# A change to a kernel

A Trainium2 kernel in raw Bass. Each change is traced through the code before it is run; then its result is given, and at the end why.

## The inputs

From the reference program:

~~~python
D_MODEL = 1024
BATCH = 1
SEQ = 512
DEPTH = 2
HEAD_DIM = 64
SCALE = HEAD_DIM ** -0.5
ROPE_THETA = 10000.0
NORM_EPS = 1e-5
BAND = 128
A_HEADS = 8
A_KV_HEADS = 2
A_GROUP = A_HEADS // A_KV_HEADS
CMP_BLOCK = 32
CMP_STRIDE = 16
CMP_HIDDEN = 256
SEL_BLOCK = 64
SEL_TOPK = 16
NSA_WINDOW = 512
NSA_QBLOCK = 64
N_BRANCH = 3
B_HEADS = 8
B_KV_HEADS = 2
B_GROUP = B_HEADS // B_KV_HEADS
B_WINDOW = 128
C_HEADS = 16
C_PATTERNS = ((128, 1), (512, 4), (2048, 16))
A_Q = A_HEADS * HEAD_DIM
A_KV = A_KV_HEADS * HEAD_DIM
A_GATES = A_HEADS * N_BRANCH
B_Q = B_HEADS * HEAD_DIM
B_KV = B_KV_HEADS * HEAD_DIM
EVEN_IN = A_Q + 6 * A_KV + A_GATES + B_Q + 2 * B_KV
EVEN_MIX = A_Q + B_Q
ODD_IN = 3 * C_HEADS * HEAD_DIM
ODD_MIX = C_HEADS * HEAD_DIM
FFN_HIDDEN = -(-8 * D_MODEL // (3 * 256)) * 256
N_EVEN = (DEPTH + 1) // 2
N_ODD = DEPTH // 2
N_EVEN_2 = (DEPTH + 1) // 2
N_ODD_2 = DEPTH // 2
EPS = 1e-6
NEG_INF = -1e30
Q_BLOCK = 128
FOX_WIDTH = D_MODEL // 2
FOX_HEAD_DIM = 64
def setup_inputs(seed=0):
    out = dict(first_inputs(seed))
    for name, value in second_inputs(seed + 1).items():
        if name != "x":
            out[name + "_2"] = value
    return out
def setup_inputs(seed=0):
    import zlib
    import numpy as np
    out = dict(_drawn_inputs(seed))
    spreads = {}
    factors = {'attn_norm': 3.366,
     'cmp_pe_k': 8.0,
     'cmp_pe_v': 5.282,
     'sinks': 5.37,
     'g_mix_post_2': 2.758,
     'g_cross_pre_2': 3.58,
     'g_cross_post_2': 3.038,
     'g_ffn_pre_2': 2.822,
     'g_ffn_post_2': 4.235,
     'c_conv_b_2': 4.156,
     'c_b_a_2': 54.064,
     'c_b_i_2': 23.384}
    for name, (base, spread) in spreads.items():
        noise = np.random.default_rng([zlib.crc32(name.encode()), seed]).standard_normal(out[name].shape)
        drawn = base * np.exp(spread * noise) if base else spread * noise
        out[name] = __import__('jax').numpy.asarray(drawn.astype(out[name].dtype))
    for name, factor in factors.items():
        out[name] = (out[name] * factor).astype(out[name].dtype)
    return out
~~~

## The kernel

This version passes the check below. Parts that the changes do not touch are left out, as marked.

~~~python
from contextlib import ExitStack
import numpy as np
import concourse.bass as bass
from concourse import mybir
P = 128
D = 1024
KT = D // P
T = 512
TB = T // P
MEM = 256
MB = MEM // P
FF = 2816
FJ = FF // P
HD = 64
# ... lines 15 to 17 left out
CT = 8
CW = CT * P
RING = 4
LEAD = RING - 1
DN_CHUNKS = 3
# ... lines 23 to 29 stand in the diff
PROJ_REC = PROJ_AB + 21 + 8 + 8
LINEARS = [
    ("in_e", 17, 1), ("cmp", 8, 1), ("out_e", 8, 1), ("gu0", 2 * FJ, 1), ("dn0", KT, DN_CHUNKS),
    ("qkv", 24, 1), ("out_o", 8, 1), ("gu1", 2 * FJ, 1), ("dn1", KT, DN_CHUNKS),
# ... lines 34 to 39 left out
CHUNK0, BANK0 = {}, {}
_c = _g = 0
for _name, _m, _q in LINEARS:
    CHUNK0[_name], BANK0[_name] = _c, _g
# ... lines 44 to 47 left out
CMP_CHUNKS = 8
# ... lines 49 to 75 left out
for _name, _n in [(f"g_{n}", KT) for n in GAINS] + [
        ("sink", 8), ("pe", 32), ("w2v", 128), ("w2k", 256), ("abconv", 12), ("cconv", 32),
        ("cbias", 8), ("ba", 8), ("bi", 8), ("lam", 8), ("bf", 1)]:
    SMALL[_name] = slice(_at, _at + _n)
    _at += _n
N_SMALL = _at
# ... lines 82 to 92 stand in the diff
    def at(self, n):
        return n if self.i is None else self.i * self.per + (n - self.base)
    def next(self):
        self.n += 1
        return self.at(self.n)
    def enter(self, i, first, per):
        self.i, self.per, self.base, self.before = i, per, first * per, self.n
# ... lines 100 to 105 left out
def two_stacks(nc, x_in, mem_in, weights, small_in, tables_in, rope_in, cmpmask_in, sel_dram, out):
# ... lines 107 to 109 left out
    with ctx:
# ... lines 111 to 115 left out
        w_raw = sb("w_raw", [P, RING, CW])
        w_hi = sb("w_hi", [P, RING, CW], f32r)
        w_lo = sb("w_lo", [P, RING, CW], f32r)
# ... lines 119 to 126 left out
        acc = sb("acc", [P, T])
        tab = sb("tab", [P, T + 2 * P])
        ident = sb("ident", [P, P])
        ones = sb("ones", [P, P])
        tmpa = sb("tmpa", [P, 2, T])
# ... lines 132 to 142 left out
        y_dn = sb("y_dn", [P, KT, T])
# ... lines 144 to 150 left out
        hh = place("hh", [P, FJ, T], 0, f32r)
        hl = place("hl", [P, FJ, T], 44, f32r)
        z_c = place("z_c", [P, 2, T], 0)
# ... lines 154 to 161 left out
        blk = place("blk", [P, 16, 62], 59)
# ... lines 163 to 192 left out
        y_mid = place("y_mid", [P, KT, T], 48)
# ... lines 194 to 205 left out
        ps = ctx.enter_context(nc.psum_tensor("ps", [P, 8, T], f32))
        S_BANKS, PT_BANKS, MISC = (0, 1, 2), (3, 6), 7
        NORMED_BANKS, RSTD_BANK = (4, 5), 6
        IDLE_BANK = 6
# ... lines 210 to 212 left out
        chunk_done = sem("chunk_done")
        evac_done = sem("evac_done")
# ... lines 215 to 218 left out
        out_done = sem("out_done")
# ... lines 220 to 222 left out
        x_ready = sem("x_ready")
        xh_ready, sq_ready = sem("xh_ready"), sem("sq_ready")
        xl_ready = sem("xl_ready")
        acc_ready = sem("acc_ready")
        ss_done = sem("ss_done")
        last_sq, rows_set = sem("last_sq"), sem("rows_set")
        rows_ready, rstd_ready = sem("rows_ready"), sem("rstd_ready")
        half_done, half_added = sem("half_done"), sem("half_added")
        xa_ready, xa_high, xa_low = sem("xa_ready"), sem("xa_high"), sem("xa_low")
# ... lines 232 to 248 left out
        blk_copied, blk_added = sem("blk_copied"), sem("blk_added")
# ... lines 250 to 263 left out
        def gain(name, m):
            s = SMALL[f"g_{name}"].start + m
            return small[:, s:s + 1]
        def col(name, a, b=None):
            s = SMALL[name].start
            return small[:, s + a:s + (a + 1 if b is None else b)]
# ... lines 270 to 288 left out
        def tokens(t):
            return slice(t * P, (t + 1) * P)
        def half(h):
            return slice(h * HALF, (h + 1) * HALF)
        def halves_before(name):
            return 2 * KT * list(HALVED).index(name)
# ... lines 295 to 343 left out
        def steps_causal(q, k, v, halves, scale, banks, forget=False):
            def group(t, half):
                g = new_group(t, half)
                segs = []
                for i in range(4):
                    two, j = [], 4 * half + i
                    for b in range(2):
                        rows = slice(b * HD, (b + 1) * HD)
# ... lines 352 to 397 left out
        def _(sp):
# ... lines 399 to 410 left out
            sp.dma_start(ident[:], tables_in[:, 0:P]).then_inc(const_in, 16)
            load(3, 3)
            sp.dma_start(rope[:], rope_in).then_inc(const_in, 16)
            sp.dma_start(tab[:], tables_in[:, P:P + T + 2 * P]).then_inc(const_in, 16)
            with sp.Fori(1, N_CHUNKS // RING) as i:
                for u in range(RING):
                    sp.wait_ge(lo_ready, i * RING + (u + 1 - RING))
                    load(i * RING + u, u, i)
# ... lines 419 to 433 stand in the diff
                    pool.wait_ge(hi_ready, c + 1)
                    if c >= RING:
                        pool.wait_ge(chunk_done, c + 1 - RING)
# ... lines 437 to 441 left out
                if whole:
                    before = head // RING - 1
                    with pool.Fori(before, before + whole) as i:
                        for u in range(RING):
                            pool.wait_ge(hi_ready, i * RING + (u + 1 + RING))
                            pool.wait_ge(chunk_done, i * RING + (u + 1))
                            low(u)
                for c in range(head + whole * RING, b):
                    one(c)
# ... lines 451 to 458 stand in the diff
            pairs_seen = Seq()
# ... lines 460 to 492 left out
        def _(pe):
            xl_s, mixl, hl_s = Seq(), Seq(), Seq()
            accs, pairs_seen = Seq(), Seq()
            vtoks = Seq()
            mts, projs, rows_s = Seq(), Seq(), Seq()
            def keep_busy(n, bank):
                for _ in range(n):
                    nc.tensor.matmul(ps[:, bank, 0:2 * P], ones[:], rope[:, 0, 0:2 * P], start=True, stop=True)
            def product(dst, slot, tile, hi, lo, first, last):
                w = slice(tile * P, (tile + 1) * P)
# ... lines 503 to 509 stand in the diff
                    g = g0 + m
                    if i is not None:
                        pe.wait_ge(evac_done, i * RING + (g - 3))
                    elif g >= 4:
                        pe.wait_ge(evac_done, g - 3)
                    for k in range(n_k):
                        c = c0 + m * per_tile + k // CT
                        if k % CT == 0:
                            pe.wait_ge(lo_ready, chunk_at(c + 1, i, RING * per_tile))
                        if m == 0 and ready is not None and (i is None or after_first is None and name not in TOGETHER):
                            ready(k)
                        if k in hooks:
                            hooks[k]()
                        hi, lo = rhs(m, k)
                        last = product(ps[:, g % 4, 0:n], c % RING, k % CT, hi, lo, k == 0, k == n_k - 1)
                        if k % CT == CT - 1 or k == n_k - 1:
                            last.then_inc(chunk_done, 1)
# ... lines 527 to 537 left out
                def side_by_side_halves():
# ... lines 539 to 541 left out
                    for h, ms in ((0, (0, 1)), (0, (2,)), (1, (0, 1, 2))):
                        pe.wait_ge(lo_ready, c0 + ms[-1] + 1)
                        for k in range(n_k):
# ... lines 545 to 548 left out
                            for m in ms:
                                last = product(ps[:, (g0 + m) % 4, half(h)], (c0 + m) % RING, k,
                                               xh[:, k, half(h)], xl[:, k, half(h)], k == 0, k == n_k - 1)
                                if h == 1 and k == n_k - 1:
                                    last.then_inc(chunk_done, 1)
                whole = tiles // RING
                first = 0
                together = TOGETHER.get(name, 1)
                if together > 1:
                    if name in HALVED:
                        side_by_side_halves()
# ... lines 560 to 571 stand in the diff
                    first = 1
                if whole - first == 1:
                    for m in range(first * RING, whole * RING):
                        out_tile(m, None)
# ... lines 576 to 581 left out
            def x_tiles(m, k):
# ... lines 583 to 587 left out
            def mix_tile_ready(n):
                def ready(k):
# ... lines 590 to 598 left out
            def sum_squares_and_rows(n=T):
                sum_squares(n)
                for t in range(n // P):
                    last = nc.tensor.matmul(ps[:, IDLE_BANK, t:t + 1], acc[:, tokens(t)], ones[:, 0:1],
                                            start=t == 0, stop=t == n // P - 1)
                last.then_inc(ss_done, 1)
            def value_tokens(name, steps):
                c0, n_v = CHUNK0[name] + TILES[name], V_CHUNKS[name]
                for v in range(n_v):
                    h, c, slot = v // 4, v % 4, (c0 + v) % RING
# ... lines 609 to 629 left out
            def row_sums(between=None):
                accs.n += KT - 2
                rows_s.next()
                pe.wait_ge(acc_ready, accs.n)
                for t in range(TB):
                    nc.tensor.matmul(ps[:, MISC, t:t + 1], acc[:, tokens(t)], ones[:, 0:1], start=t == 0,
                                     stop=False)
                if between is not None:
                    keep_busy(2, between)
                pe.wait_ge(last_sq, rows_s.n)
                for t in range(TB):
                    last = nc.tensor.matmul(ps[:, MISC, t:t + 1], tmpa[:, 1, tokens(t)], ones[:, 0:1],
                                            start=False, stop=t == TB - 1)
                last.then_inc(ss_done, 1)
            def half_row_sums(h, bank):
                if h == 0:
                    accs.n += KT - 2
                    pe.wait_ge(acc_ready, accs.n)
                rows_s.next()
                pe.wait_ge(last_sq, rows_s.n)
                for t in range(TB // 2):
                    nc.tensor.matmul(ps[:, bank, t:t + 1], acc[:, tokens(h * TB // 2 + t)], ones[:, 0:1],
                                     start=t == 0, stop=False)
                for t in range(TB // 2):
                    last = nc.tensor.matmul(ps[:, bank, t:t + 1], tmpa[:, 1, tokens(h * TB // 2 + t)],
                                            ones[:, 0:1], start=False, stop=t == TB // 2 - 1)
                last.then_inc(ss_done, 1)
            def half_broadcast(h, bank):
                pe.wait_ge(rows_ready, rows_s.n)
                for t in range(TB // 2):
                    at = h * TB // 2 + t
                    last = nc.tensor.matmul(ps[:, bank, tokens(t)], stat[:, 2, at:at + 1].broadcast_to([P, P]),
                                            ident[:], start=True, stop=True)
                last.then_inc(rstd_ready, 1)
            def down_by_halves(name, ready):
                linear(name, FJ, lambda m, k: (hh[:, k, :], hl[:, k, :]), ready=ready, spared=1)
                c, g = CHUNK0[name] + DN_CHUNKS * (KT - 1), BANK0[name] + KT - 1
                hooks = {7: lambda: half_row_sums(0, MISC), 11: lambda: half_broadcast(0, MISC)}
                pe.wait_ge(evac_done, g - 3)
                for h, a, b in ((0, 0, CT), (1, 0, CT // 2), (0, CT, FJ), (1, CT // 2, FJ)):
                    dst = ps[:, g % 4 if h == 0 else HALF_BANK, 0:HALF]
                    for k in range(a, b):
                        if h == 0 and k % CT == 0:
                            pe.wait_ge(lo_ready, c + k // CT + 1)
                        if h == 1 and k in hooks:
                            hooks[k]()
                        last = product(dst, (c + k // CT) % RING, k % CT, hh[:, k, half(h)], hl[:, k, half(h)],
                                       k == 0, k == FJ - 1)
                        if h == 1 and (k % CT == CT - 1 or k == FJ - 1):
# ... lines 679 to 684 stand in the diff
                row_sums(bank if wait < 8 else None)
                keep_busy(2, bank)
                broadcast_rows()
                keep_busy(wait, bank)
            def broadcast_rows():
                pe.wait_ge(rows_ready, rows_s.n)
                for t in range(TB):
                    last = nc.tensor.matmul(ps[:, MISC, tokens(t)], stat[:, 2, t:t + 1].broadcast_to([P, P]),
                                            ident[:], start=True, stop=True)
                last.then_inc(rstd_ready, 1)
# ... lines 695 to 708 left out
            def attention(steps, hooks, last_of=None, begun=0):
                s0 = pairs_seen.n
                pairs_seen.n += len(steps)
                for s in range(begun, len(steps) + LAG):
# ... lines 713 to 716 left out
                    if TURN <= s < len(steps) + TURN:
                        for a in range(2):
# ... lines 719 to 722 left out
                            for sg in steps[s - TURN]:
                                for kb in range(sg["two"][a]["nk"] // P):
                                    first = sg["weights"].start + kb * P
# ... lines 726 to 858 left out
                    last = nc.tensor.matmul(ps[rows, g["bank"], tokens(j)], v_diag[:, a, j, :],
                                            pc_t[:, i % 2, a, :], start=False, stop=True)
# ... lines 861 to 890 left out
            def feed_forward(f):
                linear(f"gu{f}", KT, x_tiles, ready=x_tile_ready, after_first=sum_squares)
                hl_s.n += FJ
                def hidden_ready(k):
# ... lines 895 to 907 left out
            def memory_attention(e):
# ... lines 909 to 912 left out
                linear(name, KT, lambda m, k: (mem_h[:, k, :], mem_l[:, k, :]), n=MEM,
                       ready=kv_ready, after_first=sum_squares)
                projs.n += 8
                for v in range(V_CHUNKS[name]):
# ... lines 917 to 929 left out
                    last.then_inc(chunk_done, 1)
# ... lines 931 to 934 left out
                linear(f"xo{e}", KT, x_tiles, ready=mix_tile_ready(mts.n))
                norm_rows(f"gu{2 + e}")
                linear(f"gu{2 + e}", KT, x_tiles, ready=x_tile_ready)
# ... lines 938 to 949 stand in the diff
            pe.wait_ge(cum_ready, 2)
            value_tokens("ab_in", UF)
            attention(UF, {}, begun=BEGUN)
            def ab_ready(k):
                if k == 0:
                    keep_busy(2, IDLE_BANK)
# ... lines 956 to 963 stand in the diff
                before = g - 4
                if before < BANK0["rec"]:
# ... lines 966 to 993 left out
            linear("c_out", KT, lambda m, k: (y_h[:, k, :], y_l[:, k, :]),
                   ready=states_ready,
                   in_fourth={0: lambda: sum_squares_and_rows(MEM)})
# ... lines 997 to 1019 left out
        def _(act):
# ... lines 1021 to 1040 left out
            def publish_square(src, m):
                square(src, m).then_inc(xh_ready, 1)
            def square_row(src, m):
                if m >= 3:
                    act.wait_ge(acc_ready, n_.acc.n + m - 2)
                if m == KT - 1:
                    n_.acc.n += KT - 2
                    A(tmpa[:, 1], src, ACT.Square).then_inc(last_sq, 1)
                    return None
                return A(acc[:] if m == 0 else tmpa[:, m % 2], src, ACT.Square)
            def publish_first(m, gname):
                A(xh[:, m], x[:, m], ACT.Copy, scale=gain(gname, m)).then_inc(xh_ready, 1)
# ... lines 1053 to 1058 stand in the diff
            def root_rows():
                act.wait_ge(var_done, n_.var.next())
# ... lines 1061 to 1080 left out
            def exponential(steps, s0, s, a):
                n, slot = 2 * (s0 + s) + a, (s0 + s) % 4
# ... lines 1083 to 1160 left out
            def root_half(h):
                act.wait_ge(var_done, n_.var.next())
                A(stat[:, 1, 2 * h:2 * h + 2], stat[:, 1, 2 * h:2 * h + 2], ACT.Sqrt).then_inc(sd_done, 1)
            def halves_out(name, gname, squared):
                before, c0 = halves_before(name), CHUNK0[name]
                def high_half(h, m):
                    act.wait_ge(xa_ready, before + h * KT + m + 1)
                    A(xh[:, m, half(h)], x[:, m, half(h)], ACT.Copy, scale=gain(gname, m)).then_inc(xa_high, 1)
                high(c0)
                act.wait_ge(acc_ready, n_.acc.n + KT - 3)
                A(tmpa[:, 1, half(0)], squared(0), ACT.Square).then_inc(last_sq, 1)
                root_half(0)
                high(c0 + 1)
                high_half(0, 0)
                high_half(0, 1)
                high(c0 + 2)
                high_half(0, 2)
                A(tmpa[:, 1, half(1)], squared(1), ACT.Square).then_inc(last_sq, 1)
                n_.acc.n += KT - 2
                for m in range(3, KT):
                    high_half(0, m)
                    if m == 4:
                        root_half(1)
                high(c0 + 3)
                for m in range(KT):
                    high_half(1, m)
# ... lines 1187 to 1192 stand in the diff
                        high(CHUNK0[name] + n_k * m + q + LEAD)
                    if m == KT - 2:
                        load_root()
# ... lines 1196 to 1202 stand in the diff
                        square_row(ps[:, (BANK0[name] + m) % 4, :], m)
                root_rows()
# ... lines 1205 to 1207 left out
            for m in range(KT):
                act.wait_ge(x_in_sem[m // 2], 16)
                A(xh[:, m], x[:, m], ACT.Copy, scale=gain("attn0", m)).then_inc(xh_ready, 1)
# ... lines 1211 to 1214 left out
            for m in range(KT):
                if m >= 3:
                    act.wait_ge(acc_ready, m - 2)
                A(ps[:, FIRST_SUM, :] if m == 0 else tmpa[:, m % 2], x[:, m], ACT.Square).then_inc(first_sq, 1)
# ... lines 1219 to 1225 stand in the diff
                return A(dst[:, 8:16, h * 31:(h + 1) * 31], zv[:, :, 1:32, s], ACT.Copy)
            highs = FIRST_TILES + 2
            for m in range(TILES["in_e"]):
# ... lines 1229 to 1236 left out
                if m in (9, 13):
                    kv = (m - 9) // 4
                    act.wait_ge(chunk_done, cmp_chunk(4 * kv + 3) + 1)
# ... lines 1240 to 1260 stand in the diff
                    act.wait_ge(evac_done, g + 1)
# ... lines 1262 to 1308 left out
            for m in range(KT - 1):
# ... lines 1310 to 1313 left out
                act.wait_ge(evac_done, BANK0["dn1"] + m + 1)
                square_row(x[:, m], m).then_inc(xh_ready, 1)
            def squared_dn1(h):
                if h == 0:
                    act.wait_ge(half_added, 1)
                else:
# ... lines 1320 to 1331 stand in the diff
                if m >= 3:
                    act.wait_ge(acc_ready, n_.acc.n + m - 2)
                A(ps[:, MISC, :] if m == 0 else tmpa[:, m % 2], bank, ACT.Square)
                A(x[:, m], bank, ACT.Copy)
                A(xh[:, m], bank, ACT.Copy, scale=gain(name, m)).then_inc(xh_ready, 1)
                if m == KT - 1:
                    n_.acc.n += KT - 1
            def renormed_first(name, gname):
                high(CHUNK0[name] + LEAD)
                for m in range(KT):
                    act.wait_ge(x_ready, n_.x.next())
# ... lines 1343 to 1345 left out
            def publish_memory(e):
                act.wait_ge(mem_in_sem, 16 * (e + 1))
                for m in range(KT):
# ... lines 1349 to 1358 stand in the diff
                for m, g in steps(f"xkv{e}"):
# ... lines 1360 to 1376 left out
            for m, g in steps("ab_in"):
# ... lines 1378 to 1399 left out
            load_memory()
# ... lines 1401 to 1407 stand in the diff
            def copy_conv(m):
# ... lines 1409 to 1444 left out
            behind = {
# ... lines 1446 to 1455 left out
            for what in REC:
                high(REC_CHUNK[what] + LEAD)
                if what in behind:
                    behind[what]()
            load_memory()
# ... lines 1461 to 1466 stand in the diff
            V = nc.vector
# ... lines 1468 to 1499 left out
            def publish_square(m):
                dve.wait_ge(xh_ready, n_.xh.next())
                accumulate(m)
            def publish_first(m, gname):
                dve.wait_ge(xh_ready, n_.xh.next())
                V.scalar_tensor_tensor(out=xl[:, m], in0=x[:, m], scalar=gain(gname, m),
                                       in1=fp(xh)[:, m], op0=ALU.mult,
# ... lines 1507 to 1513 stand in the diff
                                ALU.add).then_inc(var_done, 1)
                dve.wait_ge(sd_done, n_.sd.next())
                link(V.reciprocal(dst[:, 0:n], tmpb[:, 0, 0:n]))
            def inverse_rms_columns(eps, n=TB):
                dve.wait_ge(ss_done, n_.ss.next())
                V.tensor_scalar(stat[:, 1, 0:n], ps[:, IDLE_BANK, 0:n], 1.0 / D, eps, ALU.mult,
                                ALU.add).then_inc(var_done, 1)
                dve.wait_ge(sd_done, n_.sd.next())
                return V.reciprocal(stat[:, 2, 0:n], stat[:, 1, 0:n])
            def inverse_rms_rows(eps):
                dve.wait_ge(ss_done, n_.ss.next())
                V.tensor_scalar(stat[:, 1], ps[:, MISC, 0:TB], 1.0 / D, eps, ALU.mult, ALU.add).then_inc(var_done, 1)
                dve.wait_ge(sd_done, n_.sd.next())
                V.reciprocal(stat[:, 2], stat[:, 1]).then_inc(rows_ready, 1)
                dve.wait_ge(rstd_ready, n_.rows.next())
# ... lines 1529 to 1556 left out
            def split_mix(g, hi, lo):
                dve.wait_ge(mixh_ready, n_.mixh.next())
                rows, t = slice(4 * g["half"], 4 * g["half"] + 4), g["t"]
                dst = xl[:, rows, tokens(t)] if lo is None else lo[:, t, rows, :]
                V.tensor_tensor(dst, ps[:, g["bank"], :].rearrange("p (f q) -> p f q", f=4),
                                fp(hi)[:, rows, tokens(t)], ALU.subtract).then_inc(mixl_ready, 1)
            def attention(steps, hooks, hi=xh, lo=None):
                s0 = n_.pairs.n
                n_.pairs.n += len(steps)
                for s in range(len(steps) + LAG):
                    slot = (s0 + s) % 4
# ... lines 1568 to 1674 left out
            for m in range(TILES["in_e"]):
# ... lines 1676 to 1684 left out
                dst = (z_c[:, m] if m < 2 else rot0[:, m % 2, 0] if m < 5
                       else q_p0[:, m - 5] if m < 9 else rot0[:, m % 2, 0] if m < 13 else gate_f[:])
# ... lines 1687 to 1700 stand in the diff
                    dve.wait_ge(cmp_turned, 1)
# ... lines 1702 to 1706 left out
                if 2 <= m < 13:
                    out_tile = k_r0[:, m - 2] if m < 5 else q_r0[:, m - 5]
# ... lines 1709 to 1713 left out
            for g in range(2):
                rows = slice(g * HD, (g + 1) * HD)
# ... lines 1716 to 1766 left out
            for m in range(KT - 1):
                dve.wait_ge(chunk_done, CHUNK0["dn1"] + DN_CHUNKS * (m + 1))
                residual(m, ps[:, (BANK0["dn1"] + m) % 4, :]).then_inc(evac_done, 1)
                publish_square(m)
# ... lines 1771 to 1779 stand in the diff
                                    ALU.add).then_inc(var_done, 1)
                def inverse(h):
                    dve.wait_ge(sd_done, n_.sd.next())
                    V.reciprocal(stat[:, 2, 2 * h:2 * h + 2], stat[:, 1, 2 * h:2 * h + 2]).then_inc(rows_ready, 1)
# ... lines 1784 to 1789 stand in the diff
                                           op1=ALU.subtract).then_inc(xa_low, 1)
                out_half(0)
                variance(0)
                inverse(0)
                dve.wait_ge(rstd_ready, n_.rows.next())
                updated(0, 0)
# ... lines 1796 to 1806 stand in the diff
                updated(1, 0)
                for m in range(1, KT):
# ... lines 1809 to 1815 stand in the diff
                    V.tensor_tensor(x[:, KT - 1, half(0)], ps[:, (BANK0["dn1"] + KT - 1) % 4, 0:HALF],
                                    x[:, KT - 1, half(0)], ALU.add).then_inc(half_added, 1)
                else:
                    dve.wait_ge(chunk_done, CHUNK0["dn1"] + DN_CHUNKS * KT)
                    V.tensor_tensor(x[:, KT - 1, half(1)], ps[:, HALF_BANK, 0:HALF],
                                    x[:, KT - 1, half(1)], ALU.add).then_inc(evac_done, 1)
            def final_half(h, m, rstd_bank):
                return V.scalar_tensor_tensor(out=x[:, m, half(h)], in0=x[:, m, half(h)], scalar=gain("final", m),
                                              in1=rstd_bank, op0=ALU.mult, op1=ALU.mult)
# ... lines 1825 to 1827 left out
            def add_normed(y, name, m):
                bank = ps[:, NORMED_BANKS[m % 2], :]
                if m >= 2:
                    dve.wait_ge(xl_ready, n_.xl.n)
                link(V.tensor_tensor(bank, y[:, m], ps[:, RSTD_BANK, :], ALU.mult))
# ... lines 1833 to 1839 stand in the diff
                        dve.wait_ge(last_sq, n_.rows.n + 1)
                    V.tensor_copy(y[:, m], ps[:, (BANK0[name] + m) % 4, :]).then_inc(evac_done, 1)
                    if m < KT - 1:
                        publish_square(m)
            def add_normed_rows(y, name, gname=None):
                x0 = n_.x.n
                def normed(m):
                    if m >= 3:
                        dve.wait_ge(x_ready, x0 + m - 2)
                    return mark(V.tensor_tensor(ps[:, 4 + m % 3, :], y[:, m], ps[:, MISC, :], ALU.mult))
                def add(m, n):
                    dve.wait_ge(dve_self, n)
                    x_updated(V.scalar_tensor_tensor(out=x[:, m], in0=ps[:, 4 + m % 3, :], scalar=gain(name, m),
                                                     in1=x[:, m], op0=ALU.mult, op1=ALU.add))
                add(0, normed(0))
                n = normed(1)
                for m in range(1, KT):
                    after = normed(m + 1) if m < KT - 1 else None
                    add(m, n)
                    n = after
                    if gname:
                        publish_first(m - 1, gname)
                if gname:
# ... lines 1863 to 1872 stand in the diff
                publish_square(KT - 1)
            def publish_memory(e):
                for m in range(KT):
                    dve.wait_ge(mem_hi, n_.memh.next())
                    accumulate(m, MEM)
                    V.scalar_tensor_tensor(out=mem_l[:, m], in0=mem[:, m], scalar=gain(f"mem{e}", m),
                                           in1=fp(mem_h)[:, m], op0=ALU.mult,
                                           op1=ALU.subtract).then_inc(mem_ready, 1)
            def memory_attention(e):
# ... lines 1882 to 1898 left out
                for m, bank in tiles(f"xq{e}"):
# ... lines 1900 to 1902 left out
                    dve.wait_ge(evac_done, BANK0[f"xq{e}"] + m + 1)
                    V.engine_nop().then_inc(proj_ready, 1)
                attention(UX, {})
                copies_out(f"xo{e}", y_mid)
                inverse_rms_rows(1e-6)
# ... lines 1908 to 1938 stand in the diff
                magnitude(fw[:, 1], fw[:, 0]).then_inc(act_in, 1)
# ... lines 1940 to 1946 left out
            for m, bank in tiles("ab_in"):
# ... lines 1948 to 2166 left out
    first = np.empty((17 + CMP_CHUNKS, P, CW), np.float32)
    for m in range(TILES["in_e"]):
        first[in_e_chunk(m)] = by_tile[m]
    first[17 + CMP_CHUNKS - V_CHUNKS["in_e"]:] = values.reshape(P, -1, CW).transpose(1, 0, 2)
    for q in range(CMP_CHUNKS):
        first[cmp_chunk(q)] = moving[q]
# ... lines 2173 to 2225 left out
~~~

## The check

Each version is built for the chip and then run in the instruction-level simulator with its race detector on. The run must end, and the outputs must be finite and agree with the reference within bounds. A version can fail by a data race, a semaphore race, a deadlock, NaN or inf, wrong values, a read of memory that it has not written, or a refusal by the build. The simulator fills memory that was never written with NaN and refuses most reads of bytes that still belong to an earlier tile.

## Change 1, to the kernel above

~~~diff
--- before.py
+++ after.py
@@ -23,7 +23,6 @@
 NEG = -1.0e30
 ATANH_TERMS = 9
 CONST_DMAS = 3
-X_TOTAL = 5 * KT
 FIRST_TILES = 2
 FIRST_SUM = 5
 PROJ_AB = 14 + 16
@@ -82,11 +81,12 @@
 SUMS = ["in_e", "gu0", "qkv", "gu1", "final", "ab_in", "mem0", "ab_out", "xq0", "xo0", "gu2", "dn2",
         "c_u", "mem1", "c_out", "xq1", "xo1", "gu3", "dn3"]
 HALF = T // 2
-HALVED = {"ab_in": "dn1", "c_u": "dn2"}
+HALVED = {"ab_in": "dn1", "c_u": "dn2", "out": "dn3"}
 HALF_BANK = 6
 TOGETHER = {"ab_in": 3, "gu2": 3, "c_u": 3, "gu3": 3, "c_out": 3}
 ROWS = ["final", "ab_in", "xo0", "gu2", "dn2", "c_u", "xo1", "gu3", "dn3"]
-ADDS = {name: KT - 2 if name in ROWS else KT - 1 for name in SUMS}
+WHOLE = ["ab_in", "gu2", "c_u", "gu3"]
+ADDS = {name: KT - 2 if name in ROWS and name not in WHOLE else KT - 1 for name in SUMS}
 class Seq:
     def __init__(self):
         self.n, self.i, self.per, self.base = 0, None, 0, 0
@@ -419,15 +419,20 @@
             for c in range(N_CHUNKS // RING * RING, N_CHUNKS):
                 sp.wait_ge(lo_ready, c + 1 - RING)
                 load(c, c % RING)
-            for m in range(0, KT, 2):
-                sp.wait_ge(x_ready, X_TOTAL - KT + m + 2)
-                sp.dma_start(out[:, m:m + 2], x[:, m:m + 2]).then_inc(out_done, 16)
-            sp.wait_ge(out_done, KT // 2 * 16)
+            for h in range(2):
+                for m in range(0, KT, 2):
+                    sp.wait_ge(xa_ready, halves_before("out") + h * KT + m + 2)
+                    sp.dma_start(out[:, m:m + 2, half(h)], x[:, m:m + 2, half(h)]).then_inc(out_done, 16)
+            sp.wait_ge(out_done, KT * 16)
         @block.gpsimd
         def _(pool):
             nc.gpsimd.memset(ones[:], 1.0).then_inc(pool_set, 1)
             def low(slot):
-                nc.gpsimd.tensor_tensor(w_lo[:, slot], w_raw[:, slot], w_hi.bitcast(f32)[:, slot],
+                w = w_hi.bitcast(f32)
+                half = CT * P // 2
+                nc.gpsimd.tensor_tensor(w_lo[:, slot, 0:half], w_raw[:, slot, 0:half], w[:, slot, 0:half],
+                                        ALU.subtract)
+                nc.gpsimd.tensor_tensor(w_lo[:, slot, half:], w_raw[:, slot, half:], w[:, slot, half:],
                                         ALU.subtract).then_inc(lo_ready, 1)
             def lows(a, b):
                 def one(c):
@@ -451,8 +456,11 @@
             def sum_up(name):
                 first = list(TOGETHER).index(name) * (KT - 1)
                 before = sum(ADDS[n] for n in SUMS[:SUMS.index(name)])
-                for m in range(1, KT - 1):
-                    pool.wait_ge(sq_ready, first + m + 1)
+                for m in range(1, KT):
+                    if m < KT - 1:
+                        pool.wait_ge(sq_ready, first + m + 1)
+                    else:
+                        pool.wait_ge(last_sq, sum(1 + (n in ("final", "dn2", "dn3")) for n in ROWS[:ROWS.index(name) + 1]))
                     if m > 1:
                         pool.wait_ge(acc_ready, before + m - 1)
                     nc.gpsimd.tensor_tensor(acc[:], acc[:], tmpa[:, m % 2], ALU.add).then_inc(acc_ready, 1)
@@ -503,7 +511,8 @@
                 nc.tensor.matmul(dst, w_hi[:, slot, w], hi, start=first, stop=False)
                 nc.tensor.matmul(dst, w_hi[:, slot, w], lo, start=False, stop=False)
                 return nc.tensor.matmul(dst, w_lo[:, slot, w], hi, start=False, stop=last)
-            def linear(name, n_k, rhs, n=T, ready=None, after_first=None, looped=True, in_fourth=None, spared=0):
+            def linear(name, n_k, rhs, n=T, ready=None, after_first=None, looped=True, in_fourth=None, spared=0,
+                       behind=0):
                 c0, g0, tiles = CHUNK0[name], BANK0[name], TILES[name] - spared
                 per_tile = -(-n_k // CT)
                 def out_tile(m, i, hooks={}):
@@ -560,12 +569,12 @@
                     else:
                         side_by_side_tiles(together)
                     for m in range(together, RING):
-                        out_tile(m, None, (in_fourth or {1: row_sums, 3: broadcast_rows}) if m == together else {})
+                        out_tile(m, None, (in_fourth or {2: whole_row_sums, 4: broadcast_rows}) if m == together else {})
                     first = 1
                 elif after_first is not None or not looped:
                     for m in range(RING if looped else tiles):
                         out_tile(m, None)
-                        if m == 0 and after_first is not None:
+                        if m == behind and after_first is not None:
                             after_first()
                     if not looped:
                         return
@@ -679,6 +688,14 @@
                             last.then_inc(chunk_done, 1)
                     if h == 0 and b == FJ:
                         last.then_inc(half_done, 1)
+            def whole_row_sums():
+                accs.n += KT - 1
+                rows_s.next()
+                pe.wait_ge(acc_ready, accs.n)
+                for t in range(TB):
+                    last = nc.tensor.matmul(ps[:, MISC, t:t + 1], acc[:, tokens(t)], ones[:, 0:1], start=t == 0,
+                                            stop=t == TB - 1)
+                last.then_inc(ss_done, 1)
             def norm_rows(behind, wait=8):
                 bank = BANK0[behind] % 4
                 pe.wait_ge(evac_done, BANK0[behind] - 3)
@@ -938,12 +955,11 @@
                 hl_s.n += FJ
                 def hidden_ready(k):
                     pe.wait_ge(hl_ready, hl_s.n - FJ + k + 1)
-                if e == 0:
-                    down_by_halves("dn2", hidden_ready)
-                    return
-                linear("dn3", FJ, lambda m, k: (hh[:, k, :], hl[:, k, :]), ready=hidden_ready)
-                row_sums()
-                broadcast_rows()
+                down_by_halves(f"dn{2 + e}", hidden_ready)
+                if e:
+                    bank = (BANK0["dn3"] + KT - 1) % 4
+                    half_row_sums(1, bank)
+                    half_broadcast(1, bank)
             linear("ab_in", KT, x_tiles, ready=x_tile_ready)
             projs.n += 21
             pe.wait_ge(sel_ready, 1)
@@ -956,8 +972,7 @@
                     pe.wait_ge(mixl_ready, mts.n)
                 if k >= 4:
                     pe.wait_ge(feat_ready, k - 3)
-            linear("ab_out", KT, x_tiles, ready=ab_ready,
-                   after_first=lambda: (keep_busy(6, IDLE_BANK), sum_squares_and_rows(MEM)))
+            linear("ab_out", KT, x_tiles, ready=ab_ready, after_first=lambda: sum_squares_and_rows(MEM), behind=1)
             memory_attention(0)
             linear("c_u", KT, x_tiles, ready=x_tile_ready)
             def rec_bank_free(g):
@@ -1053,6 +1068,8 @@
                 ins = square_row(x[:, m], m)
                 if ins is not None:
                     ins.then_inc(sq_ready, 1)
+                else:
+                    n_.acc.n += 1
             def load_root():
                 act.wait_ge(rows_set, 1)
                 A(stat[:, 0], stat[:, 0], ACT.Sqrt)
@@ -1187,6 +1204,8 @@
                     ins = square_row(x[:, m], m)
                     if ins is not None:
                         ins.then_inc(sq_ready, 1)
+                    else:
+                        n_.acc.n += 1
             def squares_out(name, y, n_k=1):
                 for m in range(KT):
                     for q in range(n_k):
@@ -1196,7 +1215,7 @@
                     if m < KT - 1:
                         act.wait_ge(evac_done, BANK0[name] + m + 1)
                         square_row(y[:, m], m).then_inc(xh_ready, 1)
-                        if name == "dn2" and m == KT - 2:
+                        if name[:2] == "dn" and m == KT - 2:
                             return
                     else:
                         act.wait_ge(chunk_done, CHUNK0[name] + n_k * KT)
@@ -1219,7 +1238,8 @@
                 if m == 2:
                     high(FIRST_TILES + 1)
             n_.acc.n += KT - 1
-            def block_half(kv, h, s):
+            def block_half(kv, h):
+                s = 1 - h
                 zv = z_c[h * HD:(h + 1) * HD, kv].rearrange("p (c r s) -> p r c s", r=8, s=2)
                 dst = blk[s * HD:(s + 1) * HD]
                 A(dst[:, 0:8, h * 31:(h + 1) * 31], zv[:, :, 0:31, s], ACT.Copy)
@@ -1240,21 +1260,19 @@
                     A(hid_t[0:BLK, kv], ps[0:BLK, 4 + kv, 0:256], ACT.Silu).then_inc(cmp_act, 1)
                 if m == 1:
                     act.wait_ge(evac_done, 1)
-                    for h in range(2):
-                        block_half(0, h, 0)
-                        last = block_half(0, h, 1)
-                    last.then_inc(blk_copied, 1)
+                    block_half(0, 0)
+                    block_half(0, 1).then_inc(blk_copied, 1)
                 if 2 <= m < 13:
                     src = q_p0[:, m - 5] if 5 <= m < 9 else rot0[:, m % 2, 0]
                     swap_halves(rot0[:, m % 2, 1], src, g)
                 if m == 3:
                     act.wait_ge(cmp_blk, 1)
-                if 3 <= m < 7:
-                    last = block_half(1, (m - 3) // 2, (m - 3) % 2)
-                    if m == 6:
+                if 3 <= m < 5:
+                    last = block_half(1, m - 3)
+                    if m == 4:
                         last.then_inc(blk_copied, 1)
-                if m in (2, 7):
-                    kv = m // 7
+                if m in (2, 5):
+                    kv = m // 5
                     act.wait_ge(blk_added, kv + 1)
                     A(blk_h[:, kv, :, 0:62], blk[:], ACT.Copy).then_inc(blk_hi, 1)
                 if m == 13:
@@ -1320,12 +1338,14 @@
                     act.wait_ge(evac_done, BANK0["dn1"] + KT)
                 return x[:, KT - 1, half(h)]
             halves_out("ab_in", "mix_pre0", squared_dn1)
-            def squared_dn2(h):
-                if h == 0:
-                    act.wait_ge(half_done, 2)
-                    return ps[:, (BANK0["dn2"] + KT - 1) % 4, 0:HALF]
-                act.wait_ge(chunk_done, CHUNK0["dn2"] + DN_CHUNKS * KT)
-                return ps[:, HALF_BANK, 0:HALF]
+            def squared_dn(e):
+                def squared(h):
+                    if h == 0:
+                        act.wait_ge(half_done, e + 2)
+                        return ps[:, (BANK0[f"dn{2 + e}"] + KT - 1) % 4, 0:HALF]
+                    act.wait_ge(chunk_done, CHUNK0[f"dn{2 + e}"] + DN_CHUNKS * KT)
+                    return ps[:, HALF_BANK, 0:HALF]
+                return squared
             def renormed_in_bank(m, name):
                 act.wait_ge(x_ready, n_.x.next())
                 bank = ps[:, NORMED_BANKS[m % 2], :]
@@ -1349,10 +1369,15 @@
                     square(mem[:, m], m, MEM)
                     A(mem_h[:, m], mem[:, m], ACT.Copy, scale=gain(f"mem{e}", m)).then_inc(mem_hi, 1)
             def normed_out(name):
+                late = name == "ab_out"
                 for m, g in steps(name):
-                    if m == 0 and name in ("ab_out", "c_out"):
+                    if m == late:
                         root(MEM)
                         root_rows()
+                    if late and m == 0:
+                        continue
+                    if late and m == 1:
+                        publish_square(y_mid[:, 0], 0)
                     act.wait_ge(evac_done, g + 1)
                     publish_square(y_mid[:, m], m)
             def memory_attention(e):
@@ -1401,7 +1426,7 @@
             publish_memory(0)
             normed_out("ab_out")
             memory_attention(0)
-            halves_out("c_u", "mix_pre1", squared_dn2)
+            halves_out("c_u", "mix_pre1", squared_dn(0))
             root_rows()
             for m in range(1, 4):
                 high(CHUNK0["c_u"] + m + LEAD)
@@ -1461,6 +1486,10 @@
             publish_memory(1)
             normed_out("c_out")
             memory_attention(1)
+            act.wait_ge(acc_ready, n_.acc.n + KT - 3)
+            for h in range(2):
+                A(tmpa[:, 1, half(h)], squared_dn(1)(h), ACT.Square).then_inc(last_sq, 1)
+                root_half(h)
         @block.vector
         def _(dve):
             n_ = Shared()
@@ -1507,7 +1536,7 @@
                                        op1=ALU.subtract).then_inc(xl_ready, 1)
                 n_.xl.next()
                 if m == KT - 1:
-                    n_.acc.n += KT - 2
+                    n_.acc.n += KT - 1
             def inverse_rms(dst, eps, n=T):
                 dve.wait_ge(ss_done, n_.ss.next())
                 V.tensor_scalar(tmpb[:, 0, 0:n], ps[:, MISC, 0:n], 1.0 / D, eps, ALU.mult,
@@ -1687,14 +1716,21 @@
                 scaled(dst, bank).then_inc(evac_done, 1)
                 if m == 0:
                     inverse_rms_columns(1e-5).then_inc(cols_ready, 1)
-                if m in (2, 7):
-                    kv = m // 7
+                if m in (2, 5):
+                    kv = m // 5
                     dve.wait_ge(blk_copied, kv + 1)
-                    pe_cols = col("pe", 16 * kv, 16 * kv + 16).rearrange("p (r o) -> p r o", o=1)
-                    V.tensor_tensor(blk[:], blk[:], pe_cols.broadcast_to([P, 16, 62]),
-                                    ALU.add).then_inc(blk_added, 1)
-                if m in (3, 8):
-                    kv = m // 8
+                    for s in range(2):
+                        rows, same, other = slice(s * HD, (s + 1) * HD), s * 31, (1 - s) * 31
+                        zv = z_c[rows, kv].rearrange("p (c r s) -> p r c s", r=8, s=2)
+                        pe_cols = col("pe", 16 * kv, 16 * kv + 16).rearrange("p (r o) -> p r o", o=1)[rows]
+                        for q in range(2):
+                            V.tensor_tensor(blk[rows, 8 * q:8 * q + 8, same:same + 31], zv[:, :, q:q + 31, s],
+                                            pe_cols[:, 8 * q:8 * q + 8].broadcast_to([HD, 8, 31]), ALU.add)
+                        last = V.tensor_tensor(blk[rows, :, other:other + 31], blk[rows, :, other:other + 31],
+                                               pe_cols.broadcast_to([HD, 16, 31]), ALU.add)
+                    last.then_inc(blk_added, 1)
+                if m in (3, 6):
+                    kv = m // 6
                     dve.wait_ge(blk_hi, kv + 1)
                     V.tensor_tensor(blk_l[:, kv, :, 0:62], blk[:], fp(blk_h)[:, kv, :, 0:62], ALU.subtract).then_inc(cmp_blk, 1)
                 if m == 13:
@@ -1771,9 +1807,9 @@
             def x_updated(ins):
                 ins.then_inc(x_ready, 1)
                 n_.x.next()
-            def by_halves(name, gname, eps, out_half, update):
+            def by_halves(name, gname, eps, out_half, update, turns=(2, 4, 5)):
                 before = halves_before(name)
-                banks = (MISC, (BANK0[name] - 1) % 4)
+                banks = (MISC, (BANK0[HALVED[name]] + KT - 1) % 4)
                 def variance(h):
                     dve.wait_ge(ss_done, n_.ss.next())
                     V.tensor_scalar(stat[:, 1, 2 * h:2 * h + 2], ps[:, banks[h], 0:2], 1.0 / D, eps, ALU.mult,
@@ -1784,6 +1820,8 @@
                 def updated(h, m):
                     update(h, m, ps[:, banks[h], 0:HALF]).then_inc(xa_ready, 1)
                 def low(h, m):
+                    if gname is None:
+                        return
                     dve.wait_ge(xa_high, before + h * KT + m + 1)
                     V.scalar_tensor_tensor(out=xl[:, m, half(h)], in0=x[:, m, half(h)], scalar=gain(gname, m),
                                            in1=fp(xh)[:, m, half(h)], op0=ALU.mult,
@@ -1796,11 +1834,11 @@
                 for m in range(1, KT):
                     updated(0, m)
                     low(0, m - 1)
-                    if m == 2:
+                    if m == turns[0]:
                         out_half(1)
-                    if m == 4:
+                    if m == turns[1]:
                         variance(1)
-                    if m == 5:
+                    if m == turns[2]:
                         inverse(1)
                 low(0, KT - 1)
                 dve.wait_ge(rstd_ready, n_.rows.next())
@@ -1809,7 +1847,7 @@
                     updated(1, m)
                     low(1, m - 1)
                 low(1, KT - 1)
-                n_.acc.n += KT - 2
+                n_.acc.n += KT - 1
             def add_half(h):
                 if h == 0:
                     dve.wait_ge(half_done, 1)
@@ -1833,7 +1871,7 @@
                 x_updated(V.scalar_tensor_tensor(out=bank, in0=bank, scalar=gain(name, m),
                                                  in1=x[:, m], op0=ALU.mult, op1=ALU.add))
             def copies_out(name, y, n_k=1):
-                for m in range(KT - 1 if name == "dn2" else KT):
+                for m in range(KT - 1 if name[:2] == "dn" else KT):
                     if m < KT - 1:
                         dve.wait_ge(chunk_done, CHUNK0[name] + n_k * (m + 1))
                     else:
@@ -1863,10 +1901,11 @@
                     publish_first(KT - 1, gname)
             def normed_out(name):
                 for m, bank in tiles(name):
-                    if m == 0 and name in ("ab_out", "c_out"):
+                    summed = m == (1 if name == "ab_out" else 0)
+                    if summed:
                         inverse_rms(rstd_m, 1e-6, MEM)
                     copy_out(y_mid)(m, bank).then_inc(evac_done, 1)
-                    if m == 0 and name in ("ab_out", "c_out"):
+                    if summed:
                         link(inverse_rms_columns(1e-6, MB))
                     if m:
                         publish_square(m - 1)
@@ -1908,31 +1947,30 @@
                 add_normed_rows(y_mid, f"cross_post{e}", f"ffn_pre{e}")
                 gate_up(2 + e)
                 copies_out(f"dn{2 + e}", y_dn, DN_CHUNKS)
-                if e == 0:
-                    by_halves("c_u", "mix_pre1", 1e-6, copy_half, add_normed_half)
-                    return
-                inverse_rms_rows(1e-6)
-                add_normed_rows(y_dn, "ffn_post1")
-            def copy_half(h):
+                name, gname = ("out", None) if e else ("c_u", "mix_pre1")
+                by_halves(name, gname, 1e-6, lambda h: copy_half(f"dn{2 + e}", h),
+                          lambda h, m, bank: add_normed_half(name, f"ffn_post{e}", h, m, bank),
+                          (5, 5, 6) if e else (2, 4, 5))
+            def copy_half(dn, h):
                 dve.wait_ge(last_sq, n_.rows.n + 1)
                 if h == 0:
-                    V.tensor_copy(y_dn[:, KT - 1, half(0)], ps[:, (BANK0["dn2"] + KT - 1) % 4, 0:HALF])
+                    V.tensor_copy(y_dn[:, KT - 1, half(0)], ps[:, (BANK0[dn] + KT - 1) % 4, 0:HALF])
                 else:
                     V.tensor_copy(y_dn[:, KT - 1, half(1)], ps[:, HALF_BANK, 0:HALF]).then_inc(evac_done, 1)
             normed_at = {}
-            def add_normed_half(h, m, rstd_bank):
+            def add_normed_half(name, post, h, m, rstd_bank):
                 spot = lambda m: ps[:, 4 + m % 2, half(m // 2 % 2)]
                 def normed(m):
                     n = h * KT + m - 3
                     if n > 0:
-                        dve.wait_ge(xa_ready, halves_before("c_u") + n)
+                        dve.wait_ge(xa_ready, halves_before(name) + n)
                     normed_at[m] = mark(V.tensor_tensor(spot(m), y_dn[:, m, half(h)], rstd_bank, ALU.mult))
                 if m == 0:
                     normed(0)
                 if m < KT - 1:
                     normed(m + 1)
                 dve.wait_ge(dve_self, normed_at[m])
-                return V.scalar_tensor_tensor(out=x[:, m, half(h)], in0=spot(m), scalar=gain("ffn_post0", m),
+                return V.scalar_tensor_tensor(out=x[:, m, half(h)], in0=spot(m), scalar=gain(post, m),
                                               in1=x[:, m, half(h)], op0=ALU.mult, op1=ALU.add)
             def forget_sums():
                 link(V.tensor_scalar(fw[:, 0], fw[:, 0], small[0:8, SMALL["bf"]], None, ALU.add))
~~~

### Trace

1. Hunks in order.
 - `X_TOTAL` goes. `HALVED` gains `"out": "dn3"`. `WHOLE` raises `ADDS` to 7 for ab_in, gu2, c_u, gu3.
 - SP: the output leaves in 8 half-width DMAs gated by `xa_ready`; `out_done` goes to 128.
 - Pool: `low` becomes two subtractions; `sum_up` gets m=7, gated by `last_sq`.
 - PE: `behind`; hooks `{2: whole_row_sums, 4: broadcast_rows}`; `whole_row_sums` in MISC; dn3 by halves; ab_out sums after tile 1.
 - ACT: one extra on `n_.acc`; `squares_out` returns early for any dn; `block_half` only crosses halves; kv 1 moves to m 3, 4, 5; `squared_dn(e)`; late sums in `normed_out`; a dn3 tail.
 - DVE: `KT - 1` counts; blk is partly built from `z_c`; `by_halves` gets turns and bank; `copy_half` and `add_normed_half` get parameters.

2. Output DMAs. `halves_before("out")` = 16*2 = 32. Waits are 34, 36, 38, 40 and then 42 to 48. `updated` gives 16 increments for each of ab_in, c_u and out, so the range is 33 to 48, h=0 first. Eight DMAs of 16 give 128 = `KT * 16`. The h=1 updates write `half(1)` while the first DMAs read `half(0)`, which is disjoint. No printed line still needs `X_TOTAL`.

3. `low`. The local `half` = 512 shadows the outer function only inside `low`. The columns 0:512 and 512:1024 cover CW=1024. Only the second instruction increments `lo_ready`: is the first done by then? The Trainium skill's GPSIMD page says each core starts instruction N+1 once it has finished its share of N, and completion needs all eight cores with writes drained. Neither half reads what the other wrote. Closed.

4. `sum_up` counts. `last_sq` increments by ROWS: final 2, ab_in 1 (3), xo0 (4), gu2 (5), dn2 2 (7), c_u (8), xo1 (9), gu3 (10), dn3 2 (12). The formula gives ab_in 3, gu2 5, c_u 8, gu3 10: equal. At m=7 `acc_ready` must be before+6, and `tmpa[:, 7 % 2]` is `tmpa[:, 1]`, where `square_row` puts the last square. Indices into `TOGETHER` are 0 to 3, seven `sq_ready` increments each.

5. Counters of the other engines. ACT: `square_row` adds 6 and the new else adds 1, in both places that raise `sq_ready`. DVE: `publish_first` and `by_halves` add 7. The second stands after dn1/dn2's own sum and counts ab_in/c_u. PE: `whole_row_sums` adds 7. All four WHOLE names have `in_fourth` unset, while c_out keeps its own hook. In agreement.

6. Can Pool's new wait form a cycle? Pool waits for ACT's last square. That square waits `acc_ready` n+5, Pool's adds 1 to 5, already issued. PE blocks in tile 3 at k=2 after using `lo_ready` c0+4, and the squares do not depend on tile 3. ACT did `high(c0 + 3)` before the second-half loop. No cycle. Before the next write of `acc`, ACT's `root_rows` waits on variance, which follows `ss_done`, which follows PE's read. Dropping the `tmpa` read from PE leaves Pool's as the last, also ahead of `ss_done`.

7. blk contents. `block_half(kv,0)`: s=1, rows 0-63 of z_c to blk rows 64-127, columns 0:31. `block_half(kv,1)`: s=0, to rows 0-63, columns 31:62. DVE at s=0: rows 0-63, same=0, other=31; at s=1: rows 64-127, same=31, other=0. Every quarter is written once, and the adds in place fall exactly on ACT's quarters. For q=0 the source columns are 0:31 and r goes to 0:8; for q=1 they are 1:32 into 8:16, as ACT's two copies had. `z_c[...]` [64,8,31] + `pe_cols` [64,8,1] broadcast fits. Both inputs start at the same partition, so the skill's Vector rule on two SBUF inputs in different quadrants is not touched.

8. blk order. kv 0: ACT m=1 waits evac 1; DVE m=2 waits `blk_copied` 1; ACT m=2 waits `blk_added` 1; DVE m=3 waits `blk_hi` 1 and raises `cmp_blk` 1; ACT m=3 waits that. At m=3 and 4 ACT copies kv 1, each after its swap. DVE m=5 waits `blk_copied` 2, which needs only evac up to m=4. ACT m=5 waits `blk_added` 2; DVE m=6 waits `blk_hi` 2. DVE's direct writes for kv 1 follow the last readers of kv 0: ACT's by `blk_hi` 1, its own by `cmp_blk` 1 through `blk_copied` 2. z_c[0] read at m=2 was written at m=0 and is covered through evac 1 and `blk_copied`; z_c[1] was written four tiles earlier, before `blk_copied` 2. No cycle here.

9. ab_out. PE: tiles 0, 1, sums, tiles 2, 3. DVE m=0: copy, evac. m=1: `inverse_rms`, copy, columns, `publish_square(0)`. ACT m=0: continue. m=1 (`m == late`, 1 == True): root, `root_rows`, square of `y_mid[:, 0]`, evac wait, square 1. ACT has no evac wait for y_mid 0. Is that read ordered? `root(MEM)` and `root_rows` wait on variance increments which DVE issues after the copy of tile 0. The skill gives VectorE as a strict FIFO, with a DRAIN between ops, so the copy has finished. For the cycle: `root_rows` needs the columns variance, which needs copy 1, which needs PE tile 1, already past. PE tile 4 needs evac of tile 0, given early. For c_out `late` is False and m=0 matches. `acc` is overwritten by square 0 only after `ss_done`. Sound.

10. dn3 on PE and DVE. `half_done` is 1, 2, 3 and `squared_dn(1)` waits 3. `banks[1]` = (BANK0["dn3"]+7)%4, the same as PE's `bank`. For dn2 it is the former expression if c_u directly follows; the LINEARS rows are left out. Does `half_row_sums(1, bank)` overwrite first-half results still being read? ACT's square is covered by `last_sq`. DVE's `copy_half(…, 0)` precedes `inverse(0)`, whose `rows_ready` PE awaited in `half_broadcast(0)`. Both readers closed. HALF_BANK is read by ACT first, then by DVE after `last_sq`, so no collision.

11. dn3 on ACT. `squares_out` returns at m=6. The highs reach 6*3+2+3 = 23, the last of 24 chunks, so none is lost. Then `acc_ready` n+5 frees `tmpa[:, 1]`. Square 0, `root_half(0)`, square 1, `root_half(1)` meet DVE's variance(0), then at m=5 copy and variance(1), and inverse at m=6. Variance(1) needs only PE's sums after square 1. With `gname` None `low` returns, so nobody waits on `xa_high`. Spots in banks 4 and 5 wait on `xa_ready` 32+n, already raised by DVE. `y_dn` tile 7 half 1 is written at m=5, before h=1 reads it.

12. Weighing. No fault followed from any place. The riskiest new access is ACT's read of `y_mid[:, 0]` without its own evac wait, closed by `root(MEM)`'s wait on DVE's later increment. Second is PE's reuse of dn3's last bank, closed by `pe.wait_ge(rows_ready, rows_s.n)`. What is left is in omitted lines: the position of `sum_up` among the lows, and the LINEARS order. The forecast is that the version passes.

Verdict before the run: it passes the check (chance of passing: 85 in 100).

### Result

The version passed the check.

## Why change 1 passed

A near version failed with a data race:

~~~text
RaceCondition: Single-core race (core 0)
WRITE(acc) without proper synchronization with prior op READ(acc) which is PE instruction #6730, but this WRITE is only synchronized with PE instructions through #6704.
Prior Instruction I-6099 :  PE Matmult out=[dt.float32@ps_set+3072:[[4096, 128], [1, 1]]] in=[dt.float32@ones_set:[[128, 128], [1, 1]], dt.float32@acc_set:[[512, 128], [1, 128]]] start_tensor_calc=True stop_tensor_calc=False tile_size=(128, 128) tile_position=(0, 0) 
[cut]
~~~

From that version to this one:

~~~diff
--- before.py
+++ after.py
@@ -1370,8 +1370,13 @@
                     A(mem_h[:, m], mem[:, m], ACT.Copy, scale=gain(f"mem{e}", m)).then_inc(mem_hi, 1)
             def normed_out(name):
+                late = name == "ab_out"
                 for m, g in steps(name):
-                    if m == (1 if name == "ab_out" else 0):
+                    if m == late:
                         root(MEM)
                         root_rows()
+                    if late and m == 0:
+                        continue
+                    if late and m == 1:
+                        publish_square(y_mid[:, 0], 0)
                     act.wait_ge(evac_done, g + 1)
                     publish_square(y_mid[:, m], m)
~~~

The place most easily broken is `acc` at ab_out. PE now sums it one tile later: `after_first=lambda: sum_squares_and_rows(MEM), behind=1`. Those matmuls read `acc`, and ACT's next square for m=0 overwrites it, since `square_row` and its like write `acc[:] if m == 0`. In this version ACT at m=0 does `continue`. At m=1 it runs `root(MEM)` and `root_rows()`, and only then `publish_square(y_mid[:, 0], 0)`. `root_rows` waits on `var_done`, which DVE raises in `inverse_rms_columns` after `dve.wait_ge(ss_done, ...)`, and PE raises `ss_done` on its last read of `acc`.

The near version moved only the roots to m=1 and still published square 0 at m=0, so that write waited only for the first tile's evacuation. Its message says the same: a WRITE of `acc` against a PE read by a matmul with `acc_set` and `ones_set`, the write synchronized with PE only through #6704 while the read is #6730. The message shown does not name the writing instruction, but the lines that differ move only ACT's square of `y_mid[:, 0]`, and with it moved the version passes. The deciding rule comes from the message and the code: a write of a buffer needs a wait that covers its last reader on another engine.

On a chip. No chip run of this version is shown, and a pass in the simulator leaves that open.

The trace in hindsight. The forecast was right. Step 9 decided it: it found that square 0 overwrites `acc` "only after `ss_done`", the order that the near version lacked. Step 12 ranks ACT's read of `y_mid[:, 0]` as riskiest; the near run shows that the write of `acc` beside it was the exposed access.
Step 9 is false in one place: "The skill gives VectorE as a strict FIFO, with a DRAIN between ops, so the copy has finished." The Vector page calls the DRAIN "not" a data-visibility fence. The order comes from the code: ACT has no `evac_done` wait of its own before this read, but `root(MEM)` and `root_rows` wait for `var_done` increments of instructions that DVE issues after the copy of tile 0 in its in-order queue.
Step 10 rested on the left-out LINEARS rows, step 12 on the unseen place of `sum_up`; the pass settles both for the simulator.

To carry over. When a sum on the tensor engine is moved behind a later tile, check that the next overwrite of its source on every other engine moves behind a wait that covers the sum's last read, and not only the waits on its result.
